# A change to a kernel

A Trainium2 kernel in raw Bass. Each change is traced through the code before it is run; then its result is given, and at the end why.

## The inputs

From the reference program:

~~~python
D_MODEL = 1024
BATCH = 1
SEQ = 1024
DEPTH = 1
GRID_W = 64
NORM_EPS = 1e-6
NEG_INF = -1e30
HY_D = D_MODEL // 4
HY_EMB = 33
HY_BANDS = (HY_EMB - 1) // 2
HY_FFN = 64
HY_MIN_DECAY = math.log(1e-2) / 1.5
HY_MAX_DECAY = math.log(1e-2) / 0.3
RW_N = 64
RW_D = D_MODEL // 2
RW_H = RW_D // RW_N
RW_W_LORA = 64
RW_A_LORA = 64
RW_G_LORA = 128
RW_GN_EPS = 64e-5
NA_HD = 64
NA_D = D_MODEL // 4
NA_H = NA_D // NA_HD
NA_KR = 8
NA_KC = 16
MIX_D = HY_D + RW_D + NA_D
IN_SIZES = (3 * HY_D, 3 * RW_D, RW_G_LORA, 2 * RW_W_LORA, 2 * RW_A_LORA, 3 * NA_D)
IN_D = sum(IN_SIZES)
MOE_GROUPS = 4
MOE_PER_GROUP = 8
MOE_EXPERTS = MOE_GROUPS * MOE_PER_GROUP
MOE_TOPK = 2
MOE_FF = 512
MOE_BLOCK = 256
kernel_name = 'hybrid_hyena_rwkv7_natten_hmoe_encoder'
~~~

The reference program's inputs, by name, type and shape:

~~~text
x: float32 [1, 1024, 1024]
norm1_g: float32 [1, 1024]
w_in: float32 [1, 1024, 3456]
hy_conv_w: float32 [1, 3, 768]
hy_conv_b: float32 [1, 768]
hy_w1: float32 [1, 33, 64]
hy_b1: float32 [1, 64]
hy_w2: float32 [1, 64, 64]
hy_b2: float32 [1, 64]
hy_w3: float32 [1, 64, 64]
hy_b3: float32 [1, 64]
hy_wout: float32 [1, 64, 512]
hy_freq: float32 [1, 64]
hy_skip: float32 [1, 256]
rw_mu: float32 [1, 3, 2, 512]
rw_w0: float32 [1, 2, 512]
rw_w2: float32 [1, 2, 64, 512]
rw_a0: float32 [1, 2, 512]
rw_a2: float32 [1, 2, 64, 512]
rw_kk: float32 [1, 512]
rw_ka: float32 [1, 512]
rw_rk: float32 [1, 8, 64]
rw_g2: float32 [1, 128, 512]
rw_ln_w: float32 [1, 512]
rw_ln_b: float32 [1, 512]
na_rpb: float32 [1, 4, 15, 31]
w_out: float32 [1, 1024, 1024]
norm2_g: float32 [1, 1024]
moe_wg: float32 [1, 1024, 4]
moe_bg: float32 [1, 4]
moe_we: float32 [1, 1024, 32]
moe_be: float32 [1, 32]
moe_w1: float32 [1, 32, 1024, 512]
moe_w3: float32 [1, 32, 1024, 512]
moe_w2: float32 [1, 32, 512, 1024]
norm_f_g: float32 [1024]
~~~

## The kernel

This version passes the check below. Parts that the changes do not touch are left out, as marked.

~~~python
import itertools
import math
import numpy as np
import concourse.bass as bass
from concourse import mybir
from contextlib import ExitStack, contextmanager
class Memory:
    pass
F32 = mybir.dt.float32
F32R = mybir.dt.float32r
I32 = mybir.dt.int32
U32 = mybir.dt.uint32
# ... lines 13 to 16 left out
P = 128
D = 1024
L = 1024
KD = D // P
NT = L // P
HALF = 512
HY_D, RW_D, NA_D = D // 4, D // 2, D // 4
# ... lines 24 to 26 left out
T_G, T_W, T_A, T_Q, T_NK, T_NV = 18, 19, 20, 21, 23, 25
# ... lines 28 to 32 left out
def bcast(ap, n, at=1):
    shape = list(ap.shape)
    shape.insert(at, n)
    return ap.unsqueeze(at).to_broadcast(shape)
# ... lines 37 to 43 left out
PAIRS = RW_D // P
CH = 64
NCH = L // CH
# ... lines 47 to 57 left out
def front(nc, A, S, sem):
    ctx = ExitStack()
    with ctx:
        sb = lambda n, s, t=F32: ctx.enter_context(nc.sbuf_tensor(n, s, t))
        ps = lambda n, s: ctx.enter_context(nc.psum_tensor(n, s, F32))
# ... lines 63 to 130 left out
        with nc.Block() as block:
            @block.sync
            def _(e):
                e.dma_start(S.ident[:, :], A["ident"]).then_inc(g_in, 16)
                e.dma_start(gb, A["norm1_g"].to_broadcast([P, D])).then_inc(g_in, 16)
                def load(i):
# ... lines 137 to 142 left out
                    if i >= LATE + PAIRS:
                        e.wait_ge(w_low, i - PAIRS + 1)
# ... lines 145 to 205 left out
                e.wait_ge(w_low, LATE + PAIRS)
# ... lines 207 to 337 left out
            def _(e):
# ... lines 339 to 350 left out
                def high(i):
# ... lines 352 to 354 left out
                    e.activation(wh[i % 2][:, :, :], raw(i), ACT.Copy).then_inc(w_high, 1)
                def keep(i):
# ... lines 357 to 368 left out
                    else:
# ... lines 370 to 372 left out
                        e.activation(S.proj[:, t, 0:HALF], pp[i % 2][0][:, :], ACT.Copy).then_inc(kept_a, 1)
# ... lines 374 to 425 left out
                def gate_copy(u):
                    e.wait_ge(gate_full, u + 1)
                    e.drain()
                    e.activation(x2[1], gated[:, :], ACT.Copy).then_inc(gate_done, 1)
                def gate_out(u):
# ... lines 431 to 433 left out
                    e.activation(S.proj[:, T_R + p, at:at + HF], gated[:, :], ACT.Copy, scale=pcol(p, C_LNW)).then_inc(gate_free, 1)
# ... lines 435 to 506 left out
            def _(e):
# ... lines 508 to 553 left out
                def filter_taps(t):
# ... lines 555 to 558 left out
                    e.tensor_tensor(fl[b][:, :, :], pf[b][:, :].rearrange("p (d c) -> p d c", d=2),
                                    bcast(window[:, t, :], 2), ALU.mult).then_inc(windowed, 1)
# ... lines 561 to 571 left out
                def parameters():
                    e.wait_ge(par_in, 48)
                    e.memset(S.carry[:, :, :, :], 0.0)
# ... lines 575 to 604 left out
                def decays(u):
                    p, at = span(u)
                    n0 = at // CH
                    for d in range(2):
# ... lines 609 to 615 left out
                        e.tensor_tensor(xc, xc, h.unsqueeze(2).to_broadcast([P, 8, CH]), ALU.subtract)
# ... lines 617 to 621 left out
                    if at:
                        for d in range(2):
                            e.tensor_tensor(S.carry[:, p, d, d:NCH - 1 + d], half[:, d, 0:NCH - 1], half[:, d, 1:NCH], ALU.add)
# ... lines 625 to 719 left out
HD = 64
ROWS = L // HD
KR = 8
NPAIR = NA_D // P
NB_T = 6
PRE = 8
def mixers(nc, A, S, sem):
    ctx = ExitStack()
    with ctx:
        sb = lambda n, s, t=F32: ctx.enter_context(nc.sbuf_tensor(n, s, t))
        ps = lambda n, s: ctx.enter_context(nc.psum_tensor(n, s, F32))
# ... lines 731 to 742 left out
        pr = quad(S.mix[:, 0, :])
        cross = S.mix[:, 1, :].rearrange("p (n m c) -> p n m c", n=2, m=2)
# ... lines 745 to 751 left out
        k_full, z_full, k_odd, z_odd = sem("h_k_full"), sem("h_z_full"), sem("h_k_odd"), sem("h_z_odd")
        k_kept, z_kept2, crossed = sem("h_k_kept"), sem("h_z_kept2"), sem("h_crossed")
# ... lines 754 to 760 stand in the diff
        top, tot, inv = (sb(f"n_{n}", [P, NPAIR]) for n in ("top", "tot", "inv"))
        s_ps = [ps(f"n_s{p}", [P, HALF]) for p in range(NPAIR)]
        t_ps = [ps(f"n_t{p}", [P, 4, P]) for p in range(NPAIR)]
        o_ps = [t[:, 0, :] for t in t_ps]
        f_ps = [t[:, 0:P] for t in s_ps]
        each = lambda name: [sem(f"{name}{p}") for p in range(NPAIR)]
# ... lines 767 to 773 stand in the diff
        first_bias = lambda r: first_key(r) - r + KR - 1
        done_by = lambda r: PRE + (5 * r + 6) // 2 if r >= 0 else PRE
        with nc.Block() as block:
            @block.sync
            def _(e):
                e.dma_start(skip[:, :], A["hy_skip"]).then_inc(par_in, 16)
                e.dma_start(cs[0][:, :, :, :, :], A["hy_cs"][0]).then_inc(cs_in[0], 16)
                e.dma_start(S.mix[:, 2:2 + PAIRS, :], S.proj[:, T_K:T_K + PAIRS, :]).then_inc(bonus_in, 16)
# ... lines 782 to 801 left out
                e.wait_ge(tables_in, 32)
                e.wait_ge(cleared, 16)
# ... lines 804 to 810 stand in the diff
                    e.tensor_tensor(bias[:, p, :, :], bias[:, p, :, :], bcast(band[:, :], 2 * KR - 1), ALU.add
                                    ).then_inc(bias_ready, 1)
                e.drain()
                def crossing(i):
                    e.wait_ge(z_kept2, i + 1)
                    if i:
                        e.wait_ge(cross_free, i)
# ... lines 818 to 830 stand in the diff
                        e.drain()
                        crossed_by += 1
# ... lines 833 to 838 left out
            def _(e):
# ... lines 840 to 874 left out
                def piece(n):
                    if n < 8 * FH:
                        spectrum(n)
                    else:
                        back(n - 8 * FH)
                def turn_values(s):
                    if s >= 2:
                        e.wait_ge(v_kept, s - 1)
                    for p in range(NPAIR):
# ... lines 884 to 895 stand in the diff
                        if s < ROWS - 1:
                            turn_values(s)
                for p in range(NPAIR):
# ... lines 899 to 910 stand in the diff
                            scores(p, r + 1)
# ... lines 912 to 927 stand in the diff
                    e.wait_ge(k_odd, i + 1)
                    if i:
# ... lines 930 to 956 left out
                def transform(done, before):
                    for i in range(FH):
                        if before < 8 * i + 4 <= done:
                            key_sums(i)
                        if before < 8 * i + 8 <= done:
                            signal_sums(i)
                        if before < 8 * i + 8 <= done:
                            combine_spectra(i)
                    for co in range(2 * HY_C):
                        if before < 8 * FH + BACK.index((co, FH - 1)) + 1 <= done:
                            outputs_of(co)
                        if co == 1 and before < 8 * FH + 2 * FH <= done:
                            e.drain()
                            e.tensor_tensor(S.mix[:, 0, :], zc[:, 0, :], x0[:, 0, :], ALU.mult)
                def biased(r):
                    d = first_bias(r)
                    for p in range(NPAIR):
                        e.wait_ge(s_full[p], r + 1)
                        e.scalar_tensor_tensor(out=sc[p][:, :], in0=s_ps[p][:, :], scalar=HD ** -0.5,
                                               in1=bias[:, p, d:d + KR, :].rearrange("p a c -> p (a c)"),
                                               op0=ALU.mult, op1=ALU.add)
                        e.drain()
                        e.tensor_reduce(top[:, p:p + 1], sc[p][:, :], AX.X, ALU.max, negate=True).then_inc(top_ready[p], 1)
                def totals(r):
                    e.drain()
                    for p in range(NPAIR):
                        e.wait_ge(exps[p], r + 1)
                        e.reciprocal(inv[:, p:p + 1], tot[:, p:p + 1])
                def outputs(r):
                    e.drain()
                    for p in range(NPAIR):
                        e.wait_ge(o_full[p], r + 1)
                        e.tensor_scalar(od[p][0:HD, 0:HD], o_ps[p][0:HD, 0:HD], inv[0:HD, p:p + 1], None, ALU.mult)
                        e.tensor_scalar(od[p][HD:P, HD:P], o_ps[p][HD:P, HD:P], inv[HD:P, p:p + 1], None, ALU.mult
                                        ).then_inc(o_kept[p], 1)
                def keep_outputs(r):
                    for p in range(NPAIR):
                        e.wait_ge(f_full[p], r + 1)
                        for h in (slice(0, HD), slice(HD, P)):
                            m = e.tensor_copy(S.mix[h, NB_T + p, r * HD:(r + 1) * HD], f_ps[p][h, h])
                        m.then_inc(f_kept[p], 1)
                for s in range(0, ROWS - 1):
                    e.wait_ge(v_turned, s + 1)
                    if s == 8:
                        e.wait_ge(k_full, 1)
                    e.tensor_copy(vt[:, s, :].rearrange("p (a c) -> p a c", a=NPAIR), t_ps[s % 2][:, 0:NPAIR, :]
# ... lines 1003 to 1005 left out
                e.wait_ge(bias_ready, NPAIR)
                e.wait_ge(zeroed, NPAIR)
                biased(0)
# ... lines 1009 to 1019 stand in the diff
            @block.scalar
            def _(e):
                def odd_sums(done, before):
                    for i in range(FH):
                        if before < 8 * i + 4 <= done:
                            e.wait_ge(k_full, i + 1)
                            if i:
                                e.wait_ge(y_ready, i)
                            e.activation(odd[:, 0, :, :], pk[1], ACT.Copy).then_inc(k_odd, 1)
                        if before < 8 * i + 8 <= done:
                            e.wait_ge(z_full, i + 1)
                            e.activation(odd[:, 1, :, :], pzf[1], ACT.Copy).then_inc(z_odd, 1)
                e.wait_ge(par_in, 16)
                for c in range(HY_C):
                    m = e.activation(zc[:, c, :], zc[:, c, :], ACT.Copy, scale=skip[:, c:c + 1])
                m.then_inc(skipped, 1)
                odd_sums(PRE, 0)
                for r in range(ROWS):
                    for p in range(NPAIR):
                        e.wait_ge(top_ready[p], r + 1)
                        e.activation(sc[p][:, :], sc[p][:, :], ACT.Exp, bias=top[:, p:p + 1],
                                     accum_out=tot[:, p:p + 1]).then_inc(exps[p], 1)
                    for p in range(NPAIR):
                        e.wait_ge(p_turned[p], r + 1)
                        e.activation(pt[p][:, :, :], t_ps[p][:, :, :], ACT.Copy).then_inc(p_kept[p], 1)
                    odd_sums(done_by(r - 1), done_by(r - 2))
LEVELS = 6
BACK = ([(co, i) for co in range(2) for i in range(FH - 1)] + [(co, FH - 1) for co in range(2)]
        + [(co, i) for co in range(2, 2 * HY_C) for i in range(FH)])
TILES = PAIRS * NT
GP = 2
STEPS = TILES // GP
# ... lines 1052 to 1054 left out
HU = 4
# ... lines 1056 to 1076 left out
def unit_centre(e, y, stat, u, centred):
    yy = by_head(norm_unit(y, 0, u))
    e.tensor_tensor(yy, yy, unit_stat(stat, u, 0).unsqueeze(3).to_broadcast([P, 2, 4, CH]), ALU.subtract).then_inc(centred, 1)
# ... lines 1080 to 1092 left out
def unit_scale(e, y, stat, u, root_ready, y_normed):
# ... lines 1094 to 1098 left out
    e.tensor_tensor(yy, yy, st.unsqueeze(3).to_broadcast([P, 2, 4, CH]), ALU.mult).then_inc(y_normed, 1)
# ... lines 1100 to 1108 left out
def rwkv_scan(nc, A, S, sem):
    ctx = ExitStack()
    with ctx:
        sb = lambda n, s, t=F32: ctx.enter_context(nc.sbuf_tensor(n, s, t))
        ps = lambda n, s: ctx.enter_context(nc.psum_tensor(n, s, F32))
# ... lines 1114 to 1118 left out
        half_rec = n_rec // GP
        spare = room(1, 5)[:, GP * 2 * N_OP * P:GP * 2 * N_OP * P + half_rec]
        rec = [r.rearrange("p (h d c) -> p h d c", h=2, d=2) for r in (spare, sb("s_rec", [P, half_rec])[:, :])]
        y = room(T_K, 8).rearrange("p (d n c) -> p d n c", d=2, n=TILES)
        mask, level = S.mask, S.level
        eye, eyes = sb("s_eye", [P, CH]), sb("s_eyes", [P, HU, CH])
        carry = sb("s_carry", [P, PAIRS, 2, NCH])
        al = sb("s_al", [P, LEVELS - 1, 2 * HU, CH])
        h1, t1 = sb("s_h1", [P, 2 * HU, CH]), sb("s_t1", [P, 2 * HU, CH])
        th, xx = sb("s_th", [P, GP, 2, 2, 2, CH]), sb("s_xx", [P, GP, 2, 2, CH])
        hf = sb("s_hf", [P, GP, HU, CH])
        pw = sb("s_pw", [P, 2, HU, CH])
        vu = sb("s_vu", [P, 2, GP, 2, 2, CH])
        ir = [sb(f"s_ir{j}", [P, 2, GP * 2, 2, CH]) for j in range(2)]
        mq = sb("s_mq", [P, 2, GP * 2, 2 * CH])
        st, mid, following = (sb(f"s_{n}", [P, GP, 2, CH]) for n in ("st", "mid", "following"))
# ... lines 1135 to 1150 left out
        hs = [slice(0, CH), slice(CH, P)]
        slot = lambda g, h, d, s: rec[g][:, h, d, s * CH:(s + 1) * CH]
# ... lines 1153 to 1157 left out
        h1_ready, al_ready, t1_kept = sem("s_h1_ready"), sem("s_al_ready"), sem("s_t1_kept")
        x_full, x_kept, th_full, th_kept = sem("s_x_full"), sem("s_x_kept"), sem("s_th_full"), sem("s_th_kept")
        hf_kept, akv_full, akv_kept = sem("s_hf_kept"), sem("s_akv_full"), sem("s_akv_kept")
# ... lines 1161 to 1167 stand in the diff
        scale_of = lambda n: (n - 7) // 2 if 6 <= n < 14 and n % 2 == 1 else n - 10 if 14 <= n < STEPS else None
        spread = lambda n: n < 14
# ... lines 1170 to 1175 left out
        with nc.Block() as block:
            @block.sync
# ... lines 1178 to 1184 stand in the diff
                    if n:
                        e.wait_ge(akv_full, n)
                    for g in range(GP):
                        e.dma_start(rec[g][:, :, :, S_KA * CH:(S_KA + 1) * CH], fresh[n % 2][:, g, :, :, S_KA * CH:(S_KA + 1) * CH]
                                    ).then_inc(kv_in, 16)
                    e.wait_ge(summed_c, n + 1)
                    for c in range(2):
                        e.dma_start(vu[hs[c], c, :, :, :, :].rearrange("p g h d c -> p (g h d) c"),
                                    fresh[n % 2][hs[c], :, :, :, S_V * CH:(S_V + 1) * CH].rearrange("p g h d c -> p (g h d) c")
                                    ).then_inc(kv_in, 16)
                    for g in range(GP):
                        e.dma_start(rec[g][:, :, :, CH:S_KA * CH], fresh[n % 2][:, g, :, :, CH:S_KA * CH]).then_inc(rec_in, 16)
# ... lines 1197 to 1205 left out
            def _(e):
                mm = e.matmul
                def passes(n):
                    if not isinstance(n, int):
                        e.sem_inc(passed, 1)
                def inverse_applied(m):
                    e.wait_ge(hf_kept, m * 2 + 4)
                    e.wait_ge(rec_in, m * 32 + 64)
                    e.wait_ge(akv_kept, m + 2)
                    passes(m)
                    for g in range(GP):
                        for u, (h, d) in enumerate(units):
                            for c in range(2):
                                r = hs[c ^ d]
                                i = mm(pub[d][hs[1 - c], 2 * g + h, :], hf[r, g, u, :], rec[g][r, h, d, 0:2 * CH], start=True, stop=True)
                            if g == GP - 1 and h == 1:
                                i.then_inc(pu_full, 1)
                def outputs(m):
                    e.wait_ge(tm_kept, STEPS * 4 if isinstance(m, int) and m == STEPS - 1 else m * 4 + 8)
                    passes(m)
                    for g in range(GP):
                        for h, d in units:
                            for c in range(2):
                                mm(yb[h][hs[c], g, d, :], slot(g, h, d, S_Y[c]), vu[:, c, g, h, d, :],
                                   start=(g == 0 and d == 0), stop=False, skip_group_check=True)
                def chunk_maps(m):
                    e.wait_ge(pu_kept, m * 2 + 4)
                    passes(m)
                    for g in range(GP):
                        for d in range(2):
                            for c, h in quarters:
                                b_br = rec[g][hs[1 - c], h, d, :].rearrange("p (s c) -> p s c", c=CH)[:, S_S[c]:S_Y[c] + 1:S_Y[c] - S_S[c], :]
                                i = mm(mqb[c][hs[h], 2 * g + d, :], pw[hs[1 - c], d, 2 * g + h, :], b_br, start=True, stop=True)
                    i.then_inc(mq_full, 1)
                def chunk_sums(m):
                    for g in range(GP):
                        for d in range(2):
                            for c, h in quarters:
                                i = mm(nb[c][hs[h], g, d, :], slot(g, h, d, S_S[c]), vu[:, c, g, h, d, :],
                                       start=False, stop=False, skip_group_check=True)
                    i.then_inc(summed_c, 1)
                def states(m, c):
                    if c == 0:
                        e.wait_ge(mq_kept, m + 2)
                        e.wait_ge(summed_c, m + 2)
                        e.wait_ge(st_kept, m + 2)
# ... lines 1252 to 1254 left out
                    for g in range(GP):
                        for d in range(2):
                            k = c if d == 0 else 1 - c
                            for h in hs:
                                i = mm(nb[k][h, g, d, :], mq[h, k, 2 * g + d, 0:CH], (st, mid)[c][h, g, d, :],
                                       start=False, stop=True, skip_group_check=True)
                    i.then_inc(c_full, 1)
                def outputs_by_state(m):
                    e.wait_ge(c_kept, m * 2 + 5)
                    passes(m)
                    for g in range(GP):
                        for d in range(2):
                            for h, c in quarters:
                                s0 = (st, mid)[c if d == 0 else 1 - c]
                                i = mm(yb[h][hs[c], g, d, :], mq[hs[h], c, 2 * g + d, CH:2 * CH], s0[hs[h], g, d, :],
# ... lines 1270 to 1301 left out
                def turn(f, g, back):
# ... lines 1303 to 1307 left out
                    for d in range(2):
                        for to, of in ((S_V, OP_V), (S_A, OP_A), (S_S0, OP_KB), (S_S1, OP_KB + 1)):
                            for h in range(2):
                                i = e.transpose(trb[h][:, d, to, :], op[hs[h], g, d, of, :], S.ident[hs[h], hs[h]])
                    i.then_inc(turned, 1)
                def a_k_v(f):
                    e.wait_ge(g_kept, STEPS * 2 if isinstance(f, int) and f == STEPS - 1 else f * 2 + 4)
                    e.wait_ge(kv_in, f * 64 + 64)
                    passes(f)
                    for g in range(GP):
                        for h, d in units:
                            for c in range(2):
                                i = mm(akvb[hs[c ^ d], d, 2 * g + h, :], slot(g, h, d, S_KA)[hs[c], :],
                                       vu[hs[c], c, g, h, d, :], start=True, stop=True)
# ... lines 1322 to 1423 left out
                def last(m):
# ... lines 1425 to 1427 left out
                    chunk_sums(m)
                    states(m, 0)
# ... lines 1430 to 1436 stand in the diff
                step(STEPS - 1, STEPS - 2, None)
                last(STEPS - 1)
            @block.vector
            def _(e):
                def inverse_applied(m):
                    e.wait_ge(pu_full, m * 2 + 4)
                    for c in range(2):
                        e.tensor_copy(vu[hs[1 - c], c, :, :, 1, :].rearrange("p g h c -> p (g h) c"), pub[1][hs[1 - c], :, 0:CH])
                    e.tensor_copy(pw[:, 1, :, :], pub[1][:, :, CH:2 * CH]).then_inc(pu_kept, 1)
                def maps(m):
                    e.wait_ge(mq_full, m + 2)
                    for c in range(2):
                        i = e.tensor_tensor(mq[:, c, :, :], mqb[c][:, :, :],
                                            ir[m % 2][:, c, :, :, :].rearrange("p e q c -> p e (q c)"), ALU.add)
                    i.then_inc(mq_kept, 1)
                def states(m, c):
                    e.wait_ge(c_full, m * 2 + (c + 3))
                    if c == 1:
                        e.wait_ge(st_kept, m + 2)
                    p, i = m // NT * GP, m % NT
                    for d in range(2):
                        k = c if d == 0 else 1 - c
                        s = e.tensor_tensor((mid, following)[c][:, :, d, :], nb[k][:, :, d, :],
                                            carry[:, p:p + GP, d, 2 * i + c].unsqueeze(2).to_broadcast([P, GP, CH]),
                                            ALU.mult)
                    s.then_inc(c_kept, 1)
                def products(f, g):
                    e.wait_ge(g_full, f * 2 + (g + 1))
                    if f > 1:
                        e.wait_ge(kv_in, f * 64 - 64)
                        e.wait_ge(rec_in, f * 32)
                    for h in range(2):
                        i = e.tensor_tensor(fresh[f % 2][:, g, h, :, S_Y0 * CH:SLOTS * CH].rearrange("p d (k c) -> p d k c", k=2),
                                            gb[h][:, :, :, :], bcast(mask[:, :, :], 2, 2), ALU.mult)
# ... lines 1471 to 1531 left out
                def last(m):
# ... lines 1533 to 1535 left out
                    maps(m)
                    states(m, 0)
                    states(m, 1)
                    unit_variance(e, y, stat, NORM_UNITS - 2, (u_squared, NORM_UNITS - 1), u_eps)
                    unit_scale(e, y, stat, NORM_UNITS - 2, (u_root, NORM_UNITS - 1), u_normed)
                e.memset(st[:, :, :, :], 0.0)
                for c in range(NCH):
                    e.tensor_copy(carry[:, :, 0, c], S.carry[:, :, 0, c])
                    e.tensor_copy(carry[:, :, 1, c], S.carry[:, :, 1, NCH - 1 - c])
                e.drain()
                e.memset(carry[:, :, :, NCH - 1], 0.0)
# ... lines 1547 to 1555 stand in the diff
            def _(e):
                def inverse_applied(m):
                    e.wait_ge(pu_full, m * 2 + 3)
                    for c in range(2):
                        e.activation(vu[hs[1 - c], c, :, :, 0, :].rearrange("p g h c -> p (g h) c"), pub[0][hs[1 - c], :, 0:CH], ACT.Copy)
                    e.activation(pw[:, 0, :, :], pub[0][:, :, CH:2 * CH], ACT.Copy).then_inc(pu_kept, 1)
                def outputs(m):
# ... lines 1563 to 1565 left out
                    for h in range(2):
                        o = e.activation(yt[:, p * GP:(p + 1) * GP, TILE_ORDER.index(i), :, hs[h]], yb[h][:, :, :, :], ACT.Copy)
                    o.then_inc(y_kept, 1)
                def state(m):
                    e.wait_ge(c_kept, m * 2 + 5)
                    e.activation(st[:, :, :, :], following[:, :, :, :], ACT.Copy).then_inc(st_kept, 1)
                def turned_kept(f, g):
                    e.wait_ge(turned, f * 2 + (g + 1))
                    e.activation(fresh[f % 2][:, g, 0, :, S_V * CH:S_Y0 * CH].rearrange("p d (s c) -> p d s c", c=CH), trb[0], ACT.Copy
                                 ).then_inc(tm_kept, 1)
                def receptances(f):
                    j = f % 2
                    e.wait_ge(turned, f * 2 + 2)
                    e.activation(ir[j][:, :, :, 1, :].rearrange("p c e t -> p e c t"),
                                 op[:, :, :, OP_R, :].rearrange("p g d (c t) -> p (g d) c t", c=2), ACT.Copy
                                 ).then_inc(op_free, 1)
                def a_k_v(f):
                    e.wait_ge(akv_full, f + 1)
                    for g in range(GP):
                        i = e.activation(rec[g][:, :, :, 0:CH].rearrange("p h d c -> p d h c"), akvb[:, :, 2 * g:2 * g + 2, :], ACT.Copy)
# ... lines 1586 to 1590 left out
                def step(n, back, front):
# ... lines 1592 to 1596 left out
                    for l in range(1, LEVELS):
# ... lines 1598 to 1606 left out
                        if l < LEVELS - 1:
                            for g in range(GP):
                                e.wait_ge(th_full, n * 10 + (2 * (l - 1) + g + 1))
                                e.activation(th[:, g, :, :, :, :].rearrange("p b k q c -> p b (k q c)"), both[g], ACT.Copy
# ... lines 1611 to 1619 left out
                    for g in range(GP):
                        e.wait_ge(th_full, n * 10 + (8 + g + 1))
                        e.activation(hf[:, g, :, :].rearrange("p (b q) c -> p b q c", b=2), ts[g][:, :, :, :], ACT.Copy
# ... lines 1623 to 1632 left out
                for h in range(2):
                    i = e.activation(eye[hs[h], :], S.ident[hs[h], hs[h]], ACT.Copy)
                i.then_inc(eye_ready, 1)
                e.drain()
                for j in range(2):
                    for c in range(2):
                        e.activation(ir[j][:, c, :, 0, :], bcast(eye[:, :], GP * 2), ACT.Copy)
                e.activation(eyes[:, :, :], bcast(eye[:, :], HU), ACT.Copy).then_inc(eyes_ready, 1)
                e.sem_inc(hf_kept, 2)
                e.sem_inc(akv_kept, 1)
# ... lines 1643 to 1652 stand in the diff
                    for g in range(GP):
                        ab = fresh[f % 2][:, g, :, :, S_BA * CH:(S_BA + 1) * CH].rearrange("p h d c -> p (h d) c")
                        hh = h1[:, g * HU:(g + 1) * HU, :]
# ... lines 1656 to 1658 left out
                        e.tensor_tensor(hh, ab, bcast(level[:, 0, :], HU), ALU.mult)
                        e.drain()
                        e.tensor_tensor(hh, hh, bcast(eye[:, :], HU), ALU.add).then_inc(h1_ready, 1)
                        e.tensor_tensor(al[:, 0, g * HU:(g + 1) * HU, :], ab, bcast(level[:, 1, :], HU), ALU.mult
                                        ).then_inc(al_ready, 1)
                    ab = fresh[f % 2][:, :, :, :, S_BA * CH:(S_BA + 1) * CH].rearrange("p g h d c -> p (g h d) c")
                    for l in range(2, LEVELS):
                        if before is not None:
                            e.wait_ge(x_full, before * 10 + 2 * l)
                        e.tensor_tensor(al[:, l - 1, :, :], ab, bcast(level[:, l, :], 2 * HU), ALU.mult).then_inc(al_ready, 1)
# ... lines 1669 to 1677 left out
def clear_beyond(e, S, zero, done):
    e.dma_start(S.ys[EXPERTS:BLOCKS, :, :].rearrange("b p d -> p b d"), bcast(zero, OVER)).then_inc(done, 16)
WO_T = T_G
GROUPS, PER_GROUP = 4, 8
EXPERTS = GROUPS * PER_GROUP
# ... lines 1683 to 1686 left out
OVER = 2 * L // BLK - 1
BLOCKS = EXPERTS + OVER
def output_and_router(nc, A, S, sem, w_in):
    ctx = ExitStack()
    with ctx:
        sb = lambda n, s, t=F32: ctx.enter_context(nc.sbuf_tensor(n, s, t))
        ps = lambda n, s: ctx.enter_context(nc.psum_tensor(n, s, F32))
# ... lines 1694 to 1706 left out
        tokens = lambda t: slice(TILE_ORDER[t] * P, (TILE_ORDER[t] + 1) * P)
        token_tile = lambda t: S.mix[:, :, tokens(t)]
        gate_of = lambda t: S.proj[:, T_R:T_R + PAIRS, tokens(t)]
# ... lines 1710 to 1718 left out
        h2_ready, h2_stored, turned, kept = sem("o_h2"), sem("o_h2_stored", True), sem("o_turned"), sem("o_kept")
# ... lines 1720 to 1723 left out
        G, E, Q = GROUPS, PER_GROUP, EXPERTS
# ... lines 1725 to 1735 left out
        with nc.Block() as block:
            @block.sync
            def _(e):
                e.dma_start(wr[:, :, :], A["w_router"]).then_inc(par_in, 16)
                e.dma_start(br[:, :], A["b_router"].to_broadcast([P, NL])).then_inc(par_in, 16)
                e.dma_start(gb[:, :], A["norm2_g"].to_broadcast([P, D])).then_inc(par_in, 16)
# ... lines 1742 to 1744 left out
                e.dma_start(down[:, :], A["rt_down"].to_broadcast([P, E])).then_inc(rt_in, 16)
                e.dma_start(S.iota[:, :], A["rt_iota"].to_broadcast([P, P])).then_inc(rt_in, 16)
# ... lines 1747 to 1773 left out
            def _(e):
                def project_tile(t):
# ... lines 1776 to 1779 left out
                    for k in range(KD):
                        if t == 0:
                            e.wait_ge(w_low, k + 1)
                        for h in range(2):
                            cut = slice(h * HALF, (h + 1) * HALF)
# ... lines 1785 to 1799 left out
                def turn_y(t, bank):
                    if t >= 2 * (NORM_UNITS // 2 - 1):
                        e.wait_ge(u_normed, 1)
                    for p in range(PAIRS):
                        i = e.transpose(bank[:, p, :], y[:, 0, p * NT + t, :], S.ident[:, :])
# ... lines 1805 to 1808 left out
                for t in range(NT):
# ... lines 1810 to 1818 left out
                    for k in range(KD):
                        i = e.transpose(tp[k // 4][:, k % 4, :], h2[:, k * P:(k + 1) * P], S.ident[:, :])
# ... lines 1821 to 1841 left out
            def _(e):
# ... lines 1843 to 1853 left out
                def choose(t):
                    lo = S.logits[:, t, :]
                    of_group = og[:, :].unsqueeze(2).to_broadcast([P, G, E])
# ... lines 1857 to 1874 left out
                    e.tensor_tensor(chosen[:, t, :].rearrange("p (g e) -> p g e", g=G), bcast(osum[:, :], G), of_group, ALU.mult
                                    ).then_inc(m_ready, 1)
                    for k in range(2):
                        e.tensor_tensor(S.picked[:, t, k, :].rearrange("p (g e) -> p g e", g=G), bcast(oe[:, k, :], G),
# ... lines 1879 to 1965 left out
            def _(e):
                def high(t):
                    e.wait_ge(gated, t + 1)
                    e.activation(mh[t % 2], token_tile(t), ACT.Copy).then_inc(m_high, 1)
                high(0)
                for k in range(KD):
                    e.wait_ge(S.wo_in[k // 2], 32)
                    e.activation(wh[:, k, :], wo[:, k, :], ACT.Copy).then_inc(w_high, 1)
# ... lines 1974 to 1976 left out
                for t in range(NT):
# ... lines 1978 to 1989 left out
                    e.activation(h2t[:, 4:8, :], tp[1][:, :, :], ACT.Copy).then_inc(kept, 1)
# ... lines 1991 to 2001 left out
def load_matrix(e, A, room, n, j, which, done):
    of = A[("moe_w1", "moe_w3", "moe_w2")[n]]
    e.dma_start(room[n][j], of[ds(which, 1), :, :, :].rearrange("o p k c -> (o p) k c")).then_inc(done, 16)
def experts(nc, A, S, sem, w_in):
    ctx = ExitStack()
    with ctx:
        sb = lambda n, s, t=F32: ctx.enter_context(nc.sbuf_tensor(n, s, t))
        ps = lambda n, s: ctx.enter_context(nc.psum_tensor(n, s, F32))
# ... lines 2010 to 2020 left out
        py = [ps(f"e_py{j}", [P, HALF]) for j in range(2)]
# ... lines 2022 to 2026 left out
        stepped, passed = sem("e_stepped"), sem("e_passed")
        NP = EXPERTS // 2
        Q, ROWS = EXPERTS, 2 * NT
# ... lines 2030 to 2039 left out
        def piece(j, s):
            return (w1, w3)[s // 4][j][:, 2 * (s % 4):2 * (s % 4) + 2, :].rearrange("p k f -> p (k f)")
# ... lines 2042 to 2046 left out
        with nc.Block() as block:
            @block.sync
            def _(e):
                for n in range(EXPERTS - 2):
                    for k, (done, count) in enumerate(((low, n * PIECES + RING), (low, n * PIECES + PIECES),
                                                       (down_done, n + 1))):
                        e.wait_ge(done, count)
# ... lines 2054 to 2121 left out
            def _(e):
                def split(j, s):
                    e.activation(rh[s % RING][:, :], piece(j, s), ACT.Copy).then_inc(high, 1)
# ... lines 2125 to 2130 left out
                def expert(j, n, half_n, next_half):
# ... lines 2132 to 2153 left out
                    e.activation(at, pa[:, :, :], ACT.Copy).then_inc(a_kept, 1)
# ... lines 2155 to 2159 left out
                    e.activation(yo[j][:, 0:HALF], py[0][:, :], ACT.Copy).then_inc(y_kept, 1)
# ... lines 2161 to 2177 left out
            def _(e):
# ... lines 2179 to 2226 left out
                def owners():
                    done = wide[:, 0:OVER, :]
# ... lines 2229 to 2307 left out
        f_idx, f_x, f_w, f_turned, f_kept, f_h, f_silu, f_act, f_at, f_ak, f_y, f_yk, f_st = v
# ... lines 2309 to 2314 left out
        with nc.Block() as block:
            @block.sync
            def _(e):
                def body(b):
                    e.wait_ge(f_st, b * 16 + 16)
                    e.sem_inc(passed, 1)
# ... lines 2321 to 2335 left out
            def _(e):
                def body(b):
# ... lines 2338 to 2342 left out
                    e.wait_ge(f_kept, b + 1)
# ... lines 2344 to 2359 left out
            def _(e):
                def body(b):
                    e.wait_ge(f_turned, b + 1)
                    e.tensor_copy(xt[:, 0:4, :], tp[0][:, :, :])
                    e.tensor_copy(xt[:, 4:8, :], tp[1][:, :, :]).then_inc(f_kept, 1)
# ... lines 2365 to 2373 left out
            def _(e):
                def body(b):
# ... lines 2376 to 2378 left out
                    e.sem_inc(passed, 1)
# ... lines 2380 to 2382 left out
def combine(nc, A, S, sem, out):
    ctx = ExitStack()
    with ctx:
        sb = lambda n, s, t=F32: ctx.enter_context(nc.sbuf_tensor(n, s, t))
        ps = lambda n, s: ctx.enter_context(nc.psum_tensor(n, s, F32))
# ... lines 2388 to 2399 left out
        with nc.Block() as block:
            @block.sync
            def _(e):
                e.dma_start(gb, A["norm_f_g"].to_broadcast([P, D])).then_inc(par_in, 16)
# ... lines 2404 to 2466 left out
    def sem(name, kept=False):
        s = (whole if kept else ctx).enter_context(nc.semaphore(name))
        if not kept:
            used.append(s)
        return s
    yield sem
    S.cleared.close()
    S.cleared, S.past = ctx, used
# ... lines 2475 to 2480 left out
        sb = lambda n, s, t=F32: ctx.enter_context(nc.sbuf_tensor(n, s, t))
        S = Memory()
        S.cleared, S.past = ExitStack(), []
        S.proj = sb("proj", [P, CT, L])
        S.proj_at = nc.sbuf_base - CT * L * 4
        S.ident, S.ones = sb("ident", [P, P]), sb("ones", [P, 1])
        S.rpar = sb("rpar", [P, PAIRS, N_PAR])
        S.carry = sb("carry", [P, PAIRS, 2, NCH])
        S.norm = sb("hy_norm", [P, HY_C])
        S.x2 = S.proj[:, 0:NT, :]
        dram = lambda n, s, t=F32: nc.dram_tensor(n, s, t, kind="Internal").ap()
        S.ops = dram("scan_operands", (PAIRS, 2, NT, P, N_OP, P))
        S.filter = dram("hyena_filter", (P, 2, NT, HY_D))
        S.h2d = dram("h2_rows", (L, D))
        S.ys = dram("expert_rows", (BLOCKS, BLK, D))
        views = lambda t: S.proj[:, t:t + 2, :].rearrange("p t (n c) -> p (t n) c", c=HY_D)
        S.ztok, S.fsum, S.fdif = (views(T_HY + 2 * j) for j in range(3))
        S.cu0 = S.proj[:, T_V + 2:T_V + 4, :].rearrange("p t c -> p (t c)").rearrange(
            "p (o s n f) -> p o s n f", o=2, s=2, n=HT)
        held = ExitStack()
        S.late = held.enter_context(nc.sbuf_tensor("late", [P, 4, L], F32, side="right"))
        with semaphores(nc, ctx, S) as sem:
            front(nc, A, S, sem)
        S.mix = sb("mix", [P, KD, L])
        S.mask = S.proj[:, T_HY, 0:2 * P].rearrange("p (k c) -> p k c", k=2)
        S.level = S.proj[:, T_HY, 2 * P:2 * P + LEVELS * CH].rearrange("p (l c) -> p l c", l=LEVELS)
# ... lines 2507 to 2510 left out
        S.logits, S.gate = sb("logits", [P, NT, NL]), sb("gate", [P, NT, 2])
        S.place = sb("place", [P, NT, 2], U32)
        S.ids = sb("ids", [P, BLOCKS + 1], U32)
        S.picked = sb("picked", [P, NT, 2, EXPERTS])
        S.rank = sb("rank", [P, NT, 2])
        S.total = sb("total", [P, EXPERTS])
        S.gmax, S.top = sb("gmax", [P, NT]), sb("top", [P, 2, NT])
        S.token, S.iota = sb("token", [P, NT]), sb("iota", [P, P])
        S.idx = [sb(f"idx{j}", [P, 1], U32) for j in range(2)]
        S.over = sb("over", [P, OVER + 1], I32)
# ... lines 2521 to 2531 left out
def hyena_consts(I):
    L=1024; D=256
# ... lines 2534 to 2571 left out
def rw_consts(I):
    o={}
    L=1024
# ... lines 2575 to 2620 left out
~~~

## The check

Each version is built for the chip and then run in the instruction-level simulator with its race detector on. The run must end, and the outputs must be finite and agree with the reference within bounds. A version can fail by a data race, a semaphore race, a deadlock, NaN or inf, wrong values, a read of memory that it has not written, or a refusal by the build. The simulator fills memory that was never written with NaN and refuses most reads of bytes that still belong to an earlier tile.

## Change 1, to the kernel above

~~~diff
--- before.py
+++ after.py
@@ -754,7 +754,7 @@
         y_ready, y_full, cross_free = sem("h_y_ready"), sem("h_y_full"), sem("h_cross_free")
         bias, band = sb("n_bias", [P, NPAIR, 2 * KR - 1, HD]), sb("n_band", [P, HD])
         vt = tile(T_V, 4)[:, 0:(ROWS - 1) * NA_D].rearrange("p (s c) -> p s c", c=NA_D)
-        qd = [sb(f"n_qd{p}", [P, P]) for p in range(NPAIR)]
+        head = (slice(0, HD), slice(HD, P))
         sc = [sb(f"n_sc{p}", [P, HALF]) for p in range(NPAIR)]
         pt = [sb(f"n_pt{p}", [P, 4, P]) for p in range(NPAIR)]
         od = [sb(f"n_od{p}", [P, P]) for p in range(NPAIR)]
@@ -767,7 +767,7 @@
         att_in, bias_ready, v_turned, v_kept = sem("n_att_in"), sem("n_bias_ready"), sem("n_v_turned"), sem("n_v_kept")
         zeroed, bonus_in = sem("n_zeroed"), sem("n_bonus_in")
         tables_in, beyond_zero, cleared = sem("h_tables_in"), sem("h_beyond_zero"), sem("h_cleared")
-        q_ready, s_full, top_ready, exps = each("n_q_ready"), each("n_s_full"), each("n_top_ready"), each("n_exps")
+        s_full, top_ready, exps = each("n_s_full"), each("n_top_ready"), each("n_exps")
         p_turned, p_kept, o_full, o_kept = each("n_p_turned"), each("n_p_kept"), each("n_o_full"), each("n_o_kept")
         f_full, f_kept = each("n_f_full"), each("n_f_kept")
         first_key = lambda r: min(max(r - KR // 2, 0), ROWS - KR)
@@ -804,7 +804,6 @@
             @block.gpsimd
             def _(e):
                 for p in range(NPAIR):
-                    e.memset(qd[p][:, :], 0.0)
                     e.memset(od[p][:, :], 0.0).then_inc(zeroed, 1)
                 e.wait_ge(att_in, 32)
                 for p in range(NPAIR):
@@ -818,13 +817,6 @@
                     e.tensor_tensor(cross[:, 0, :, :], zc2[:, :, 0, :], kc[:, :, 1, :], ALU.mult).then_inc(crossed, 1)
                 crossed_by = 0
                 for r in range(ROWS):
-                    for p in range(NPAIR):
-                        if r:
-                            e.wait_ge(s_full[p], r)
-                        q = S.proj[:, T_Q + p, r * HD:(r + 1) * HD]
-                        e.tensor_copy(qd[p][0:HD, 0:HD], q[0:HD, :])
-                        e.drain()
-                        e.tensor_copy(qd[p][HD:P, HD:P], q[HD:P, :]).then_inc(q_ready[p], 1)
                     if r and crossed_by < FH and done_by(r - 2) >= 8 * (crossed_by + 1):
                         e.drain()
                         crossing(crossed_by)
@@ -884,12 +876,13 @@
                         m = e.transpose(t_ps[s % 2][:, p, :], S.proj[:, T_NV + p, s * HD:s * HD + P], S.ident[:, :])
                     m.then_inc(v_turned, 1)
                 def scores(p, r):
-                    e.wait_ge(q_ready[p], r + 1)
                     if r >= 2:
                         e.wait_ge(f_kept[p], r - 1)
                     s = first_key(r)
-                    e.matmul(s_ps[p][:, :], qd[p][:, :], S.proj[:, T_NK + p, s * HD:(s + KR) * HD],
-                             start=True, stop=True).then_inc(s_full[p], 1)
+                    for h in head:
+                        m = e.matmul(s_ps[p][h, :], S.proj[h, T_Q + p, r * HD:(r + 1) * HD], S.proj[h, T_NK + p, s * HD:(s + KR) * HD],
+                                     start=True, stop=True)
+                    m.then_inc(s_full[p], 1)
                 for n in range(PRE):
                     piece(n)
                     for s in (2 * n, 2 * n + 1):
@@ -899,12 +892,20 @@
                     scores(p, 0)
                 e.wait_ge(v_kept, ROWS - 1)
                 done = PRE
+                def turn_outputs(r):
+                    for p in range(NPAIR):
+                        e.wait_ge(o_kept[p], r + 1)
+                        e.transpose(f_ps[p], od[p][:, :], S.ident[:, :]).then_inc(f_full[p], 1)
                 for r in range(ROWS):
                     for p in range(NPAIR):
                         e.wait_ge(exps[p], r + 1)
+                        if r:
+                            e.wait_ge(o_kept[p], r)
                         for c in range(4):
                             m = e.transpose(t_ps[p][:, c, :], sc[p][:, c * P:(c + 1) * P], S.ident[:, :])
                         m.then_inc(p_turned[p], 1)
+                    if r:
+                        turn_outputs(r - 1)
                     piece(done)
                     if r + 1 < ROWS:
                         for p in range(NPAIR):
@@ -912,16 +913,14 @@
                     for p in range(NPAIR):
                         e.wait_ge(p_kept[p], r + 1)
                         for c in range(4):
-                            m = e.matmul(o_ps[p], pt[p][:, c, :], vt[:, first_key(r) + 2 * c, p * P:p * P + P],
-                                         start=(c == 0), stop=(c == 3))
+                            for h in head:
+                                m = e.matmul(o_ps[p][h, h], pt[p][:, c, h], vt[:, first_key(r) + 2 * c, p * P:p * P + P][:, h],
+                                             start=(c == 0), stop=(c == 3))
                         m.then_inc(o_full[p], 1)
-                    piece(done + 1)
-                    for p in range(NPAIR):
-                        e.wait_ge(o_kept[p], r + 1)
-                        e.transpose(f_ps[p], od[p][:, :], S.ident[:, :]).then_inc(f_full[p], 1)
-                    for n in range(done + 2, done_by(r)):
+                    for n in range(done + 1, done_by(r)):
                         piece(n)
                     done = done_by(r)
+                turn_outputs(ROWS - 1)
             @block.vector
             def _(e):
                 def key_sums(i):
@@ -1009,11 +1008,13 @@
                 transform(PRE, 4)
                 for r in range(ROWS):
                     totals(r)
+                    if r:
+                        keep_outputs(r - 1)
                     if r + 1 < ROWS:
                         biased(r + 1)
                     outputs(r)
-                    keep_outputs(r)
                     transform(done_by(r - 1), done_by(r - 2))
+                keep_outputs(ROWS - 1)
                 transform(done_by(ROWS - 1), done_by(ROWS - 2))
                 e.drain()
                 e.tensor_tensor(S.mix[:, 1, :], zc[:, 1, :], x0[:, 1, :], ALU.mult)
@@ -1161,7 +1162,7 @@
         pu_full, pu_kept, mq_full, mq_kept = sem("s_pu_full"), sem("s_pu_kept"), sem("s_mq_full"), sem("s_mq_kept")
         c_full, c_kept, y_full, y_kept = sem("s_c_full"), sem("s_c_kept"), sem("s_y_full"), sem("s_y_kept")
         summed_c, t_done = sem("s_summed_c"), sem("s_t_done")
-        zeroed, rec_in, kv_in, st_kept, passed = sem("s_zeroed"), sem("s_rec_in"), sem("s_kv_in"), sem("s_st_kept"), sem("s_passed")
+        rec_in, kv_in, st_kept, passed = sem("s_rec_in"), sem("s_kv_in"), sem("s_st_kept"), sem("s_passed")
         u_summed, u_centred, u_squared, u_eps, u_root, u_normed = (
             sem(f"s_u_{n}") for n in ("summed", "centred", "squared", "eps", "root", "normed"))
         centre_of = lambda n: (n - 6) // 2 if 6 <= n < 14 and n % 2 == 0 else n - 10 if 14 <= n < STEPS else None
@@ -1178,7 +1179,6 @@
             def _(e):
                 e.wait_ge(op_free, 1)
                 load_operands(e, S, 1)
-                e.wait_ge(zeroed, 3)
                 for n in range(STEPS):
                     e.wait_ge(g_kept, n * 2 + 2)
                     e.wait_ge(tm_kept, n * 4 + 4)
@@ -1430,7 +1430,6 @@
                     states(m, 1)
                     outputs_by_state(m)
                 first(0)
-                e.wait_ge(zeroed, 3)
                 e.addr_align(256, max_nops=0)
                 with e.Fori(0, STEPS - 1) as n:
                     step(n, n - 1, n + 1)
@@ -1547,9 +1546,6 @@
                 e.drain()
                 e.sem_inc(c_kept, 1)
                 e.sem_inc(st_kept, 2)
-                e.memset(mid[:, :, :, :], 0.0)
-                e.memset(vu[:, :, :, :, :, :], 0.0)
-                e.memset(pw[:, :, :, :], 0.0).then_inc(zeroed, 1)
                 e.wait_ge(eyes_ready, 1)
                 steps(first, step, last)
             @block.scalar
@@ -1643,10 +1639,6 @@
                 steps(first, step, last)
             @block.gpsimd
             def _(e):
-                e.memset(hf[:, :, :, :], 0.0)
-                e.memset(mq[:, :, :, :], 0.0).then_inc(zeroed, 1)
-                e.memset(rec[0][:, :, :, :], 0.0)
-                e.memset(rec[1][:, :, :, :], 0.0).then_inc(zeroed, 1)
                 e.sem_inc(rec_in, 32)
                 e.wait_ge(eye_ready, 1)
                 def levels(f, before):
~~~

### Trace

**Step 1. Hunks in order.**
- `mixers` names: `qd` (2 tiles of [P,P]) goes and `head`, two 64-wide slices, comes. `q_ready` goes.
- gpsimd: the `qd` memsets and the per-row query copies go, with their `s_full` waits.
- PE `scores`: one K=128 matmul becomes two K=64 matmuls reading `S.proj[h, T_Q+p]`.
- PE row loop: `turn_outputs(r - 1)` moves into the next row, an `o_kept[p] >= r` wait is added, and the output matmul splits by head. Pieces are regrouped.
- vector: `keep_outputs(r - 1)` follows `totals(r)`, with a tail call.
- `rwkv_scan`: semaphore `zeroed` and its waits on sync and PE go. The memsets of `mid`, `vu`, `pw`, `hf`, `mq`, `rec[0]` and `rec[1]` go.

**Step 2. Are the split scores legal and equal?** `s_ps[p][h, :]` takes 64 stationary columns from `S.proj[h, T_Q + p, r*HD:(r+1)*HD]` and 512 moving columns on the same partitions. Head 0 uses rows 0-63 and writes quadrants 0-1. Head 1 uses rows 64-127 and writes quadrants 2-3. The Trainium skill's PSUM page says a `first_mm` clears only the written quadrants of the bank, and that the measured collision between row tiles is per bank × quadrant. The block-diagonal `qd` gave exactly these two products. Completion is in program order, so the increment on the last `m` covers both. T_Q was already read here by gpsimd, and the PE already reads S.proj in `turn_values` with no wait, so those bytes date from `front`. Closed.

**Step 3. Do the interleaved output groups spoil each other?** At c=0 both heads start, then c=1..3 accumulate. `o_ps[p][h, h]` for the two heads lies in different quadrants, so neither start clears the other's bits. The largest `vt` index is 8 + 6 = 14, below 15. `outputs` reads only the two diagonal blocks. Closed.

**Step 4. Is the bank shared by `s_ps` and `f_ps` ordered?**
- Row 1: the PE waits `exps >= 2`, so `biased(1)` has read the scores. `turn_outputs(0)` then writes `f_ps`. `scores(p, 2)` waits `f_kept >= 1`, from `keep_outputs(0)`, which vector runs after `totals(1)`.
- Row 8: `turn_outputs(7)` follows `exps >= 9`, and `scores(9)` waits `f_kept >= 8`.
- Last: `turn_outputs(15)` waits `o_kept >= 16`. Those outputs follow `keep_outputs(14)` on vector, with a drain at the head of `outputs`.

`od` is rewritten by `outputs(r)` only after `keep_outputs(r-1)` saw `f_full >= r`. `t_ps` is rewritten in row r only after `o_kept >= r`. No overlap is left.

**Step 5. Can the new order deadlock?** In row r vector waits `exps >= r+1`, then `f_full >= r`. The PE delivers the latter before `piece(done)`. Then `biased(r+1)` needs `scores(r+1)`, as before. `outputs(r)` needs the matmuls before the remaining pieces, and `transform(done_by(r-1), ...)` no longer waits for this row's turning. For r=15, `done` is 8+38 = 46 and `done_by(15)` is 48, so pieces 46 and 47 run, and both stood before the last turn in the old code too. No cycle shows in the printed lines.

**Step 6. Do the waits on `zeroed` in `mixers` still add up?** One increment per p on the `od` memset remains, so `wait_ge(zeroed, NPAIR)` is met with 2.

**Step 7. In `rwkv_scan`, what does the first trip of the loop touch?** The PE runs `with e.Fori(0, STEPS - 1) as n: step(n, n - 1, n + 1)`. At n=0 `back` is -1. Is that back half run, or skipped? The body of `step` is left out, but the counts tell:
- `inverse_applied(m)` waits `hf_kept >= m*2+4` = 2, `rec_in >= 32` and `akv_kept >= 1`.
- The remaining priming lines are `e.sem_inc(hf_kept, 2)`, `e.sem_inc(rec_in, 32)` and `e.sem_inc(akv_kept, 1)`, exactly these values.
- `pu_full >= m*2+4` is 2 at m=-1, and each call adds 2 (`g == GP - 1 and h == 1`, for d=0 and d=1). So m=-1 supplies the first two increments and m=0 reaches 4, which matches its wait.
- `st_kept` is primed to 2 and `c_kept` to 1, again matching trips that begin at -1.

So the trip at m=-1 executes as a dummy pass.

**Step 8. Who writes its operands first?** The matmul is `mm(pub[d]..., hf[r, g, u, :], rec[g][r, h, d, 0:2 * CH], ...)`.
- `hf` is `sb("s_hf", ...)`. Its printed real writer is the scalar activation into `hf[:, g, :, :]` after `th_full >= n*10 + 9`, in step 0. The dummy pass waits only for the primed `hf_kept` of 2, so nothing orders it after that write. Since hf is single-buffered and `hf_kept >= 4` belongs to m=0, the dummy is not meant to read step 0's values.
- `rec[1]` is `sb("s_rec", ...)`. Columns 0:CH come from scalar `a_k_v(0)` after `akv_full >= 1`, whose product needs `kv_in >= 64`. The `vu` DMAs of n=0, part of that 64, wait `summed_c >= 1`. In the printed lines `summed_c` rises only in `chunk_sums`, and `states(-1, 0)` waits for 1, so the dummy's `chunk_sums` gives it. Columns CH:2CH come by DMA after the same wait.
- `chunk_sums(-1)` likewise reads `vu[:, c, ...]`, whose `hs[c]` half is loaded only after `summed_c >= 1`.

The removed memsets were the writers for this pass, and the removed `zeroed >= 3` waits held the PE and the DMA queue behind them. `rec[0]` lies in S.proj (`room(1, 5)`) and holds older data, but `s_hf`, `s_rec` and `s_vu` are newly allocated tiles.

**Step 9. Is the dummy result harmless?** `states(-1, ...)` multiplies `nb` by a carry column set to 0.0 (`carry[:, :, :, NCH - 1]`), and `state` copies `following` into `st`. Zero times finite data gives 0. Zero times NaN gives NaN, which would enter the state of step 0. The read itself comes earlier. `mid`, `mq` and `pw` are rewritten within the dummy before use, so those three memsets were spare; the ones on `hf`, `rec[1]` and `vu` were not.

**Step 10. Weighing.** The attention part closes. The first fault expected is the PE's first `inverse_applied` reading `hf` and `rec[1]` before anything wrote them: bytes left from tiles of `mixers`, or never written. NaN carried into `st` would be the form if the read itself were let through. If the stale bytes were accepted and finite, the zero carry would hide it, which is the remaining chance of a pass. The forecast is a refused read of unwritten or stale memory.

Verdict before the run: it reads memory that it has not written, or goes out of bounds (chance of passing: 14 in 100).

### Result

The version read memory that it had not written, or went out of bounds.

~~~text
RuntimeError: Attempt to read data for sbuf tensor s_hf (id: 66) accessed memory that's potentially conflicting with
  - n_bias (line 729, 
~~~

## Trying a fix

Step 8 found this. The refused read is of `s_hf` (id 66); `n_bias`, with line 729, the `sb` lambda of `mixers`, is the earlier owner, and the list is cut there. The repair must supply first writes to `hf`, both `rec` halves and `vu`, ordered before the dummy pass.

~~~diff
--- before.py
+++ after.py
@@ -1163,5 +1163,5 @@
         c_full, c_kept, y_full, y_kept = sem("s_c_full"), sem("s_c_kept"), sem("s_y_full"), sem("s_y_kept")
         summed_c, t_done = sem("s_summed_c"), sem("s_t_done")
-        rec_in, kv_in, st_kept, passed = sem("s_rec_in"), sem("s_kv_in"), sem("s_st_kept"), sem("s_passed")
+        zeroed, rec_in, kv_in, st_kept, passed = sem("s_zeroed"), sem("s_rec_in"), sem("s_kv_in"), sem("s_st_kept"), sem("s_passed")
         u_summed, u_centred, u_squared, u_eps, u_root, u_normed = (
             sem(f"s_u_{n}") for n in ("summed", "centred", "squared", "eps", "root", "normed"))
@@ -1180,4 +1180,5 @@
                 e.wait_ge(op_free, 1)
                 load_operands(e, S, 1)
+                e.wait_ge(zeroed, 3)
                 for n in range(STEPS):
                     e.wait_ge(g_kept, n * 2 + 2)
@@ -1431,4 +1432,5 @@
                     outputs_by_state(m)
                 first(0)
+                e.wait_ge(zeroed, 3)
                 e.addr_align(256, max_nops=0)
                 with e.Fori(0, STEPS - 1) as n:
@@ -1547,4 +1549,5 @@
                 e.sem_inc(c_kept, 1)
                 e.sem_inc(st_kept, 2)
+                e.memset(vu[:, :, :, :, :, :], 0.0).then_inc(zeroed, 1)
                 e.wait_ge(eyes_ready, 1)
                 steps(first, step, last)
@@ -1640,4 +1643,7 @@
             @block.gpsimd
             def _(e):
+                e.memset(hf[:, :, :, :], 0.0).then_inc(zeroed, 1)
+                e.memset(rec[0][:, :, :, :], 0.0)
+                e.memset(rec[1][:, :, :, :], 0.0).then_inc(zeroed, 1)
                 e.sem_inc(rec_in, 32)
                 e.wait_ge(eye_ready, 1)
~~~

The increments on `hf`, `rec[1]` and `vu` make three, so both restored waits are met, and the PE and the `rec` DMAs start after the clears. `mid`, `mq` and `pw` stay uncleared: each is fully written in the dummy pass before its first printed read. The risks are a left-out line that reads one of them earlier, or a fault of the attention part that shows only later. A pass is likelier than not. Chance of passing: 82 in 100.

The patched version read memory that it had not written, or went out of bounds.

~~~text
RuntimeError: Attempt to read data for sbuf tensor s_pw (id: 67) accessed memory that's potentially conflicting with
  - n_bias (line 729, 
~~~

### A second try, on top of the first

The `s_hf` refusal is gone, but the first patch fell short: it left `pw` uncleared on the belief that Vector and Scalar fill it in the dummy pass. The refused tile is now `s_pw` (id 67); line 729 again belongs to `n_bias`, and the list is cut there. Only `chunk_maps` reads `pw` in print. `st_kept` starts at 2 and the PE waits for 3 at m=1, which is `state(0)`'s increment; a `state(-1)` would spoil that count. In Vector's `states`, m=-1 gives p=-2 and the empty slice `carry[:, -2:0]`. So Vector and Scalar likely skip the dummy and only raise counts in left-out lines. `mid` and `mq` then lack writers as well, and all three memsets must precede `zeroed`.

~~~diff
--- before.py
+++ after.py
@@ -1549,4 +1549,6 @@
                 e.sem_inc(c_kept, 1)
                 e.sem_inc(st_kept, 2)
+                e.memset(mid[:, :, :, :], 0.0)
+                e.memset(pw[:, :, :, :], 0.0)
                 e.memset(vu[:, :, :, :, :, :], 0.0).then_inc(zeroed, 1)
                 e.wait_ge(eyes_ready, 1)
@@ -1643,4 +1645,5 @@
             @block.gpsimd
             def _(e):
+                e.memset(mq[:, :, :, :], 0.0)
                 e.memset(hf[:, :, :, :], 0.0).then_inc(zeroed, 1)
                 e.memset(rec[0][:, :, :, :], 0.0)
~~~

Every tile that the dummy pass of the PE reads in the printed lines now has a first write before the wait for three: `hf`, both `rec` halves, `vu`, `pw`, `mq`, `mid`, and `st` as before. The count stays three, because the added memsets stand in front of an incrementing one on the same engine, as in the passing kernel. The scan is then back to its old form; what remains is a late fault from the attention part, which seems unlikely. Chance of passing: 91 in 100.

The patched version passed the check.

The run confirms the patched memsets and waits; it was not run on a chip. This cures the fault but gives up the scan's part of the change; the attention rewrite stays. `mid`, `mq`, `vu` and both `rec` halves were not tested alone. "Both `rec` halves" in try 1 is unproven: `room`, which gives `rec[0]`, is left out. Its "each is fully written" fell with `s_pw`. In try 1 only the PE's loop starts after the clears; its `first(0)` stands before the wait. Try 2's skipped dummy guesses at left-out lines, and its empty slice needs an integer m, which Vector's loop, also left out, may not give.

## Why change 1 failed

The simulator refuses most reads of bytes that still belong to an earlier tile, these matmuls' reads included, so a pass released by priming alone needs operands written beforehand. Before the change the initial memsets and the waits on `zeroed` gave that; a write on another engine protects the PE only if that engine makes it and the PE's read is ordered after it.

Harm on a chip is unclear: it depends on whether Vector and Scalar take up the results of the dummy pass, and those lines are left out. If they discard them, the memsets serve only the check.

The trace in hindsight. The forecast was right. Step 8 decided it.

Step 9 is false in part. It calls the memsets of `mid`, `mq` and `pw` spare, "rewritten within the dummy before use"; the second run refused a read of `pw`. For `mid` and `mq` no run decides. Its "`states(-1, ...)` multiplies `nb` by a carry column set to 0.0" does not hold for both calls either: by the printed arithmetic i = 7, so c = 0 names column 14, which is not zeroed, and only c = 1 names column 15. The step also assumes that Vector and Scalar run `states` and `state` at m = -1, which no printed line shows.

Recounted and sound: 46 and 48 pieces, the `pu_full` counts, 64 for `kv_in`.

Step 7 inferred the back pass from counts, with `step` left out. The refusals bear it out for the PE, but not for Vector and Scalar. Its match for `st_kept` is not exact: 2 are primed, while the printed waits ask for m + 2, which is 1 at m = -1 and 2 at m = 0; that fits a dummy trip in which `state` adds nothing. For `c_kept` 1 is primed, while `outputs_by_state(-1)` asks for 3, so two increments must still come in the dummy trip. The patched version keeps the attention rewrite and passes, which agrees with steps 2 to 5.

To carry over. When initial memsets and their semaphore are removed from a software-pipelined loop, compare the first trip's wait values with the primed counts, and check that each operand of a pass satisfied by priming alone still has a writer ordered before the read; do not count a write on another engine unless that engine is shown to make it before that read.
